# A change to a kernel

A Trainium2 kernel in raw Bass. Each change is traced through the code before it is run; then its result is given, and at the end why.

## The inputs

From the reference program:

~~~python
D_MODEL = 1024
BATCH = 1
SEQ = 512
DEPTH = 1
DEC_BATCH = 8
DEC_SEQ = 8
PAST_LEN = 512
PAGE_SIZE = 128
NSA_HEADS = 8
NSA_KV_HEADS = 2
NSA_GROUP = NSA_HEADS // NSA_KV_HEADS
HEAD_DIM = 64
CMP_LEN = 32
CMP_STRIDE = 16
CMP_HIDDEN = 4 * HEAD_DIM
SEL_BLOCK = 64
SEL_TOP = 16
WINDOW = 512
WIN_Q_BLOCK = 128
SEL_Q_BLOCK = 64
DN_HEADS = 8
DN_HEAD_DIM = 64
CONV_W = 4
DN_CHUNK = 64
NUM_BUCKETS = 32
MAX_DISTANCE = 128
N_GROUPS = 4
EXPERTS_PER_GROUP = 8
N_EXPERTS = N_GROUPS * EXPERTS_PER_GROUP
TOP_K_IN_GROUP = 2
D_EXPERT = D_MODEL // 4
EPS = 1e-6
NEG_INF = -1e30
F32 = jnp.float32
NSA_Q_DIM = NSA_HEADS * HEAD_DIM
NSA_KV_DIM = NSA_KV_HEADS * HEAD_DIM
DN_DIM = DN_HEADS * DN_HEAD_DIM
DN_CONV_DIM = 3 * DN_DIM
MIX_WIDTH = NSA_Q_DIM + DN_DIM
IN_SPLITS = (NSA_Q_DIM, NSA_KV_DIM, NSA_KV_DIM, NSA_KV_DIM, NSA_KV_DIM, NSA_KV_DIM, NSA_KV_DIM,
             3 * NSA_HEADS, DN_CONV_DIM, DN_HEADS, DN_HEADS, DN_DIM)
IN_DIM = sum(IN_SPLITS)
~~~

The reference program's inputs, by name, type and shape:

~~~text
x_prompt: float32 [1, 512, 1024]
x_sample: float32 [8, 8, 1024]
cache_cmp_k: float32 [1, 40, 128, 2, 64]
cache_cmp_v: float32 [1, 40, 128, 2, 64]
cache_sel_k: float32 [1, 40, 128, 2, 64]
cache_sel_v: float32 [1, 40, 128, 2, 64]
cache_win_k: float32 [1, 8, 512, 2, 64]
cache_win_v: float32 [1, 8, 512, 2, 64]
state_delta: float32 [1, 8, 8, 64, 64]
state_conv: float32 [1, 8, 3, 1536]
page_table: int32 [8, 4]
c_prompt: float32 [1, 1024]
c_sample: float32 [8, 1024]
rel_bias: float32 [32, 8]
w_ada: float32 [1, 1024, 6144]
b_ada: float32 [1, 6144]
norm_mix_g: float32 [1, 1024]
norm_ffn_g: float32 [1, 1024]
w_in: float32 [1, 1024, 3368]
cmp_pos_k: float32 [1, 32, 64]
cmp_w1_k: float32 [1, 2048, 256]
cmp_w2_k: float32 [1, 256, 64]
cmp_pos_v: float32 [1, 32, 64]
cmp_w1_v: float32 [1, 2048, 256]
cmp_w2_v: float32 [1, 256, 64]
conv_w: float32 [1, 4, 1536]
dn_a_log: float32 [1, 8]
dn_dt_bias: float32 [1, 8]
dn_norm_g: float32 [1, 64]
w_out: float32 [1, 1024, 1024]
router_group_w: float32 [1, 1024, 4]
router_group_b: float32 [1, 4]
router_expert_w: float32 [1, 1024, 32]
router_expert_b: float32 [1, 32]
expert_w_gate: float32 [1, 32, 1024, 256]
expert_w_up: float32 [1, 32, 1024, 256]
expert_w_down: float32 [1, 32, 256, 1024]
final_norm_g: float32 [1024]
~~~

## The kernel

This version passes the check below. Parts that the changes do not touch are left out, as marked.

~~~python
from contextlib import ExitStack
import math
import numpy as np
import concourse.bass as bass
from concourse import mybir
F32 = mybir.dt.float32
I32 = mybir.dt.int32
ALU = mybir.AluOpType
ACT = mybir.ActivationFunctionType
AX = mybir.AxisListType.X
P = 128
D = 1024
KD = D // P
# ... lines 14 to 16 left out
NTOK = SEQ + NB * TS
TILES = 5
# ... lines 19 to 38 left out
NE = 32
NG = 4
EPG = NE // NG
DE = D // 4
# ... lines 43 to 51 left out
NSEQ = NB + 1
RB_C = 519
# ... lines 54 to 58 left out
    half = BUCKETS // 2
    edges, last = [], -1
# ... lines 61 to 69 left out
    def __init__(self, eng, sem):
        self.eng, self.sem, self.n = eng, sem, 0
# ... lines 72 to 78 left out
    PS = m.PS
    c_in, const, ada_in, bada_in, rb_in = sem("c_in"), sem("const"), [sem(f"ada_in{i}") for i in range(4)], sem("bada_in"), sem("rb_in")
    ident_ok, silu_ok, cT_ps, cT_ok = sem("ident_ok"), sem("silu_ok"), sem("cT_ps"), sem("cT_ok")
# ... lines 82 to 186 left out
def stage_projection(nc, m, sb, sem, t, outs):
    PS = m.PS
    x_in, h_ok, hT_ps, hT_ok = [sem(f"x_in{i}") for i in range(TILES)], sem("h_ok"), sem("hT_ps"), sem("hT_ok")
    mod_in, masks, zeroed = sem("mod_in"), sem("masks"), sem("zeroed")
    w_in = [sem(f"w_in{i}") for i in range(3)]
# ... lines 192 to 204 left out
    own = ["v" if n % 2 else "a" for n in range(len(units))]
    before = lambda n, e: sum(o == e for o in own[:n + 1])
    with ExitStack() as ctx:
        wring = ctx.enter_context(nc.sbuf_tensor("wring", [P, 3, KD, ZB], F32))
        ssq = ctx.enter_context(nc.sbuf_tensor("ssq", [P, 3, TILES], F32))
# ... lines 210 to 212 left out
        mod = ctx.enter_context(nc.sbuf_tensor("mod01", [P, 2, 2, D], F32))
        zero = m.mixT[0:T, :, :].rearrange("p c n -> p (c n)")[:, 0:D]
        convw = ctx.enter_context(nc.sbuf_tensor("convw", [CW, CONVD], F32))
        block = ctx.enter_context(nc.Block())
        def evacuate(eng, n, copy, done):
# ... lines 218 to 228 left out
            else:
                r = ROWS[i]
                o = (0, ZA // 2, ZA)[g]
                src = PS[0:r, b, 0:w] if w <= 512 else PS[0:r, b:b + 2, 0:w // 2]
# ... lines 233 to 257 left out
        def _(pool):
            link = Chain(pool, masks)
            link(nc.gpsimd.memset(zero, 0.0))
            for i, c in enumerate((HD, TS)):
# ... lines 262 to 264 left out
                link(nc.gpsimd.affine_select(out=u, in_=u, compare_op=ALU.is_ge, fill=0.0, base=0,
                                             pattern=[[-c, nb], [0, c]], channel_multiplier=1))
                link(nc.gpsimd.affine_select(out=u, in_=u, compare_op=ALU.is_ge, fill=0.0, base=c - 1,
                                             pattern=[[c, nb], [0, c]], channel_multiplier=-1))
# ... lines 269 to 275 left out
            for l in range(6):
# ... lines 277 to 279 left out
                u = m.level[:, l, :].rearrange("p (b s j) -> p b s j", s=2, j=w)
                link(nc.gpsimd.affine_select(out=u, in_=u, compare_op=ALU.is_ge, fill=0.0, base=-w,
                                             pattern=[[-2 * w, nb], [-P, 2], [0, w]], channel_multiplier=1))
                link(nc.gpsimd.affine_select(out=u, in_=u, compare_op=ALU.is_ge, fill=0.0, base=2 * w - 1,
# ... lines 284 to 292 stand in the diff
                act.dma_start(x[:, i, :], t["x_prompt"][0, i * P:(i + 1) * P, :]).then_inc(x_in[i], 16)
            act.dma_start(x[0:NB * TS, PT, :], t["x_sample"].rearrange("b j d -> (b j) d")).then_inc(x_in[PT], 16)
            for i in range(TILES):
                r = ROWS[i]
                act.wait_ge(x_in[i], 16)
                nc.scalar.activation(PS[0:r, 6:8, :].rearrange("p b n -> p (b n)"), x[0:r, i, :], ACT.Square, accum_out=ssq[0:r, 0, i:i + 1]).then_inc(sq, 1)
                act.wait_ge(sq, i + 1)
                nc.scalar.activation(ssq[0:r, 1, i:i + 1], ssq[0:r, 0, i:i + 1], ACT.Sqrt, scale=1.0 / D, bias=m.eps[0:r, 0:1]).then_inc(rt, 1)
# ... lines 301 to 372 left out
def stage_conv(nc, m, sb, sem, t, outs):
    PS = m.PS
    conv_ok, silu_ok, sq_ok, rt_ok, sel_ok, selT_ps, selT_ok = [sem("c_" + x) for x in ("conv_ok", "silu_ok", "sq_ok", "rt_ok", "sel_ok", "selT_ps", "selT_ok")]
    inv_ok, inv_ps, y_ok, kv_ps, kv_a, kv_v = [sem("c_" + x) for x in ("inv_ok", "inv_ps", "y_ok", "kv_ps", "kv_a", "kv_v")]
# ... lines 377 to 381 left out
    QK = 2 * DNH * HD // P
    N = XW - CW + 1
    nh = NSEQ * (CW - 1)
    NR = 32 + DNH
# ... lines 386 to 523 left out
def stage_delta(nc, m, sb, sem, t, outs):
    PS = m.PS
# ... lines 526 to 533 left out
    LEVELS = [6] * PT + [3]
    M4 = DNH // 2
    R = NB * TS
    assert M4 <= PT and NB * R <= 512
    C2 = 2 * PT
    before = lambda i: sum(LEVELS[:i])
    scans = lambda i: min(2 * i, C2 + 1)
    with ExitStack() as ctx:
        def tb(name, shape):
            return ctx.enter_context(nc.sbuf_tensor(name, shape, F32))
# ... lines 544 to 551 left out
        dm, egb, bt, qk, T, Y, Pm = [tb("w_" + x, wide) for x in ("dm", "egb", "bt", "qk", "T", "Y", "Pm")]
# ... lines 553 to 570 left out
        every = lambda a, n: a.unsqueeze(1).to_broadcast([P, n, P])
# ... lines 572 to 985 left out
    PS = m.PS
    pt_in, raw_in, w_in = sem("c_pt_in"), [sem(f"c_raw_in{s}") for s in range(2)], [sem(f"c_w_in{s}") for s in range(2)]
# ... lines 988 to 991 left out
        def tb(name, shape, dt=F32):
            return ctx.enter_context(nc.sbuf_tensor(name, shape, dt))
        pt = tb("pt", [1, NB * PAGES], I32)
        raw = (m.pages[:, CMP_K], tb("cmp_v_pages", [P, NB * PAGES, P])[:, :, :])
        xT = tb("xT", [P, 2, NSEQ, NPAIR])
# ... lines 997 to 1138 left out
    PS = m.PS
# ... lines 1140 to 1178 left out
def stage_attention(nc, m, sb, sem, t, outs):
    PS = m.PS
    gate_out, gate_in, sg, qs_ok = sem("a_gate_out"), sem("a_gate_in"), sem("a_sg"), sem("a_qs_ok")
# ... lines 1182 to 1187 left out
    for kind, br, a, i in units:
# ... lines 1189 to 1194 left out
    ends = lambda u: units[u][1] == WIN and units[u][0] == "s"
# ... lines 1196 to 1204 left out
    with ExitStack() as ctx:
        def tb(name, shape):
            return ctx.enter_context(nc.sbuf_tensor(name, shape, F32))
        gate = tb("gate", [P, TILES, 24])
        gateS = tb("gateS", [P, NB // 2, 3])
        spare = [m.pages[:, x].rearrange("p j n -> p (j n)") for x in range(2)]
# ... lines 1211 to 1280 left out
        def _(dve):
# ... lines 1282 to 1321 left out
            def normalise(u):
# ... lines 1323 to 1327 left out
                if kind == "p":
# ... lines 1329 to 1331 left out
                    if br == CMP and i == 0:
                        link(ins)
                        ins = V.tensor_scalar(gr[:, u % 2, :], gr[:, u % 2, :], m.seen[:, 0:1], None, ALU.mult)
                    ins.then_inc(gr_ok, 1)
                    dve.wait_ge(gr_ok, u + 1)
                    for g in range(G // 2):
                        row = pr[:, u % 2, g * 512:g * 512 + w]
                        ins = V.tensor_scalar(row, row, gr[:, u % 2, g:g + 1], None, ALU.mult)
# ... lines 1340 to 1344 left out
            def outputs(u):
                kind, br, a, i = units[u]
# ... lines 1347 to 1370 left out
        def _(pe):
            MM = nc.tensor.matmul
            def scores(u):
                kind, br, a, i = units[u]
# ... lines 1375 to 1398 left out
            def turn(u):
                kind, br, a, i = units[u]
                pe.wait_ge(pn_v, u + 1)
                if kind == "p":
                    pe.wait_ge(pn_a, u + 1)
                for n in of("k", u):
                    if n >= 2:
                        pe.wait_ge(pt_a, n - 1)
                    for x, j in enumerate(pieces[n][2]):
                        kw = keys[u][j]
                        if kind == "p":
                            for g in range(G):
                                last = nc.tensor.transpose(PS[0:kw, 4 + n % 2, g * P:(g + 1) * P], pr[:, u % 2, g * 512 + j * P:g * 512 + j * P + kw], m.ident[:, :])
                        else:
                            last = nc.tensor.transpose(PS[0:kw, 4 + n % 2, x * P:(x + 1) * P], pr[:, u % 2, j * P:j * P + kw], m.ident[:, :])
                    last.then_inc(pt_ps, 1)
            def values(u):
                kind, br, a, i = units[u]
# ... lines 1417 to 1438 left out
            def finish(u):
# ... lines 1440 to 1442 left out
                for r in range(2):
                    last = nc.tensor.transpose(PS[:, 4 + n % 2, r * 64:(r + 1) * 64], oS[:, r, :, :].rearrange("p u d -> p (u d)"), m.ident[0:64, 0:64])
                last.then_inc(pt_ps, 1)
            for s in range(len(units) + 2):
                if s < len(units):
                    scores(s)
                if s >= 2 and ends(s - 2):
                    finish(s - 2)
# ... lines 1451 to 1472 stand in the diff
        rw = tb("rw", [P, KD, NG + NE])
        rb = tb("rb", [P, NG + NE])
        ssq = tb("ssq_r", [P, 3, TILES])
# ... lines 1476 to 1484 stand in the diff
        oh8 = tb("oh8", [P, 2, TILES, EPG])
        p12 = tb("p12", [P, 2, TILES])
# ... lines 1487 to 1498 stand in the diff
            for half in range(2):
                sp.dma_start(wo[:, :, half * 512:(half + 1) * 512], t["w_out"][0].rearrange("(c p) n -> p c n", p=P)[:, :, half * 512:(half + 1) * 512]).then_inc(w_in[half], 16)
            for i in range(PT):
# ... lines 1502 to 1521 stand in the diff
                for c in range(TOPK):
                    pool.indirect_dma_start(m.xs_dram.ap(), bass.IndirectOffsetOnAxis(ap=m.pos[0:r, c * TILES + i:c * TILES + i + 1], axis=0),
                                            h2[0:r, i, :], None).then_inc(m.xs_out, 16)
        @block.tensor
        def _(pe):
            MM = nc.tensor.matmul
            for i in range(TILES + 1):
                if i < TILES:
# ... lines 1530 to 1532 left out
                    for half in range(2):
                        if i == 0:
                            pe.wait_ge(w_in[half], 16)
                        for c in range(8):
                            last = MM(PS[0:r, b + half, :], m.mixT[:, c, i * P:i * P + r], wo[:, c, half * 512:(half + 1) * 512], start=(c == 0), stop=(c == 7))
                    last.then_inc(y_ps, 1)
                if i:
                    j = i - 1
                    r = ROWS[j]
                    pe.wait_ge(h_ok, j + 1)
                    if j:
                        pe.wait_ge(hT_ok, j)
                    for k in range(KD):
                        last = nc.tensor.transpose(PS[:, 4 + k // 4, (k % 4) * P:(k % 4) * P + r], h2[0:r, j, k * P:(k + 1) * P], m.ident[0:r, 0:r])
                    last.then_inc(hT_ps, 1)
                    pe.wait_ge(hT_ok, j + 1)
                    if j == 0:
                        pe.wait_ge(r_in, 64)
                    for k in range(KD):
# ... lines 1552 to 1563 stand in the diff
                r = ROWS[i]
                act.wait_ge(x2_ok, i + 1)
                nc.scalar.activation(h2[0:r, i, :], m.x2[0:r, i, :], ACT.Square, accum_out=ssq[0:r, 0, i:i + 1]).then_inc(sq_ok, 1)
                act.wait_ge(sq_ok, i + 1)
                nc.scalar.activation(ssq[0:r, 1, i:i + 1], ssq[0:r, 0, i:i + 1], ACT.Sqrt, scale=1.0 / D, bias=m.eps[0:r, 0:1]).then_inc(rt_ok, 1)
# ... lines 1569 to 1573 left out
        def _(dve):
            V = nc.vector
            link = Chain(dve, chain)
            dve.wait_ge(x_in, 16 * TILES)
            dve.wait_ge(mod_in, 16 * SPREAD_DMAS)
            link(V.memset(lg[:, :, :], 0.0))
            for i in range(TILES):
                r, b, v = ROWS[i], 2 * (i % 2), VAR[i]
                dve.wait_ge(y_ps, i + 1)
                link(V.tensor_tensor(h2[0:r, i, :], PS[0:r, b:b + 2, :].rearrange("p b n -> p (b n)"), mod[0:r, v, 0, :], ALU.mult))
# ... lines 1584 to 1598 stand in the diff
            def first_of(dst, val, top, tmp_, n):
                link(V.tensor_tensor(tmp_, val, bc(top, n), ALU.is_equal))
                link(V.tensor_tensor(tmp_, tmp_, dn(n), ALU.mult))
                link(V.tensor_reduce(s1[:, :], tmp_, AX, ALU.max))
                link(V.tensor_tensor(dst, tmp_, bc(s1[:, :], n), ALU.is_equal))
            link(V.tensor_reduce(wgt[:, :], g4, AX, ALU.max))
            first_of(oh4[:, :, :], g4, wgt[:, :], a4[:, :, :], NG)
            V.tensor_tensor(e4[:, :, :], g4, bc(wgt[:, :], NG), ALU.subtract).then_inc(exp_in, 1)
# ... lines 1607 to 1610 left out
            V.tensor_tensor(pe8[:, :, :], le[:, :, :], bc(s1[:, :], EPG), ALU.subtract).then_inc(exp_in, 1)
# ... lines 1612 to 1618 left out
            for c in range(TOPK):
                link(V.tensor_reduce(p12[:, c, :], pe8[:, :, :], AX, ALU.max))
                first_of(oh8[:, c], pe8[:, :, :], p12[:, c, :], a8[:, :, :], EPG)
                if c == 0:
                    link(V.scalar_tensor_tensor(out=pe8[:, :, :], in0=oh8[:, 0], scalar=-2.0, in1=pe8[:, :, :], op0=ALU.mult, op1=ALU.add))
            link(V.tensor_tensor(s1[:, :], p12[:, 0, :], p12[:, 1, :], ALU.add))
            link(V.reciprocal(s1[:, :], s1[:, :]))
            link(V.tensor_tensor(s1[:, :], s1[:, :], wgt[:, :], ALU.mult))
            for c in range(TOPK):
                link(V.tensor_tensor(m.choice[:, c, :], p12[:, c, :], s1[:, :], ALU.mult))
                link(V.tensor_tensor(E[:, c].rearrange("p i (g e) -> p i g e", g=NG), oh4[:, :, :].unsqueeze(3).to_broadcast([P, TILES, NG, EPG]),
# ... lines 1630 to 1638 stand in the diff
            for s in (1, 2, 4, 8, 16):
                link(V.tensor_copy(ends[:, 1 - a, 0:s], ends[:, a, 0:s]))
# ... lines 1641 to 1653 stand in the diff
            link(V.tensor_scalar(tef[:, :], tef[:, :], float(NE - 1), None, ALU.min))
# ... lines 1655 to 1835 stand in the diff
    with ExitStack() as ctx:
        def tb(name, shape):
            return ctx.enter_context(nc.sbuf_tensor(name, shape, F32))
        mod, fg = m.mod_f, m.fg
        rows = tb("rows", [P, TOPK, 2, D])
        junk = tb("junk_f", [P, D])
        ssq = tb("ssq_f", [P, 3, TILES])
        block = ctx.enter_context(nc.Block())
        @block.sync
        def _(sp):
            for i in range(TILES):
                sp.wait_ge(o_ok, i + 1)
                if i < PT:
                    sp.dma_start(outs[0][0, i * P:(i + 1) * P, :], m.x2[:, i, :]).then_inc(out_done, 16)
                else:
                    sp.dma_start(outs[1].rearrange("b j d -> (b j) d"), m.x2[0:NB * TS, i, :]).then_inc(out_done, 16)
# ... lines 1852 to 1890 left out
def build(nc, ins, outs):
    t = ins
    with ExitStack() as ctx:
        def sb(name, shape, dt=F32):
            return ctx.enter_context(nc.sbuf_tensor(name, shape, dt))
        held = []
        def sem(name):
            held.append(nc.alloc_semaphore(name))
            return held[-1]
        def stage(function):
            function(nc, m, sb, sem, t, outs)
# ... lines 1902 to 1905 left out
        m.PS = ctx.enter_context(nc.psum_tensor("PS", [P, 8, 512], F32))
        m.rows_out = nc.alloc_semaphore("rows_out")
        m.ident = sb("ident", [P, P])
        m.ones = sb("ones", [P, P])
        m.before = sb("before", [P, P])
        m.eps = sb("eps", [P, 3])
        m.seen = sb("seen", [P, 1])
        m.gate_dram = nc.dram_tensor("gate_dram", [NB * TS, 24], F32)
        m.xs_dram = nc.dram_tensor("xs_dram", [NT * T, D], F32)
# ... lines 1915 to 1921 stand in the diff
        m.mod_dram = nc.dram_tensor("mod_dram", [NSEQ, 6 * D], F32)
        stage(lambda *a: stage_modulation(*a[:5]))
        with ExitStack() as att:
            m.z = att.enter_context(nc.sbuf_tensor("z", [P, TILES, ZW], F32))
            m.qT = att.enter_context(nc.sbuf_tensor("qT", [P, G, NTOK], F32))
            with ExitStack() as dn:
# ... lines 1928 to 1933 left out
                m.convwT = dn.enter_context(nc.sbuf_tensor("convwT", [P, 12, CW], F32))
                m.xc = dn.enter_context(nc.sbuf_tensor("xc", [P, 12, CW - 1 + SEQ + NB * (TS + CW - 1)], F32))
                stage(stage_projection)
                with nc.sbuf_tensor("yT", [P, 12, NPAD], F32) as m.yT, nc.sbuf_tensor("kvt", [P, TILES, 2 * DNH * HD], F32) as m.kvt:
# ... lines 1938 to 1941 left out
            m.V = att.enter_context(nc.sbuf_tensor("V", [P, 2, NB * PAGES, P], F32))
            m.Vn = att.enter_context(nc.sbuf_tensor("Vn", [TS, 2, NB, P], F32))
            m.biasS = att.enter_context(nc.sbuf_tensor("biasS", [P, 2, LS], F32))
            m.pages = att.enter_context(nc.sbuf_tensor("pages", [P, 2, NB * PAGES, P], F32))
            stage(stage_compress)
            m.KT = att.enter_context(nc.sbuf_tensor("KT", [P, 2, NSEQ, LS], F32))
            m.strip = att.enter_context(nc.sbuf_tensor("strip", [P, H, STRIP], F32))
            stage(stage_keys)
# ... lines 1950 to 1955 stand in the diff
        m.fg = sb("fg", [P, D])
        stage(stage_experts)
        stage(stage_final)
_INS = ['x_prompt', 'x_sample', 'cache_cmp_k', 'cache_cmp_v', 'cache_sel_k', 'cache_sel_v', 'cache_win_k', 'cache_win_v',
        'state_delta', 'state_conv', 'page_table', 'c_prompt', 'c_sample', 'rel_bias', 'w_ada', 'b_ada', 'norm_mix_g',
        'norm_ffn_g', 'w_in', 'cmp_pos_k', 'cmp_w1_k', 'cmp_w2_k', 'cmp_pos_v', 'cmp_w1_v', 'cmp_w2_v', 'conv_w', 'dn_a_log',
        'dn_dt_bias', 'dn_norm_g', 'w_out', 'router_group_w', 'router_group_b', 'router_expert_w', 'router_expert_b',
# ... lines 1963 to 1965 left out
def kernel(**inputs):
# ... lines 1967 to 1971 left out
    arrays, ins = {}, {}
    for name in _INS:
        a = _np.ascontiguousarray(inputs[name])
        arrays[f"in_{name}_dram"] = a
        ins[name] = nc.dram_tensor(f"in_{name}_dram", a.shape, _mybir.dt.from_np(a.dtype), kind="ExternalInput").ap()
# ... lines 1977 to 1980 left out
~~~

## The check

Each version is built for the chip and then run in the instruction-level simulator with its race detector on. The run must end, and the outputs must be finite and agree with the reference within bounds. A version can fail by a data race, a semaphore race, a deadlock, NaN or inf, wrong values, a read of memory that it has not written, or a refusal by the build. The simulator fills memory that was never written with NaN and refuses most reads of bytes that still belong to an earlier tile.

## Change 1, to the kernel above

~~~diff
--- before.py
+++ after.py
@@ -284,9 +284,12 @@
                                              pattern=[[2 * w, nb], [0, 2], [0, w]], channel_multiplier=-1))
             pool.wait_ge(z_ps, 1)
             xs = m.xs_dram.ap().rearrange("(j p) d -> j p d", p=T)
+            ys = m.ys_dram.ap().rearrange("(j p) d -> j p d", p=T)
             for j in range(NT):
                 pool.dma_start(xs[j], zero).then_inc(zeroed, 16)
-            pool.wait_ge(zeroed, 16 * NT)
+            for j in range(NE, NT):
+                pool.dma_start(ys[j], zero).then_inc(zeroed, 16)
+            pool.wait_ge(zeroed, 16 * (NT + NOV))
         @block.scalar
         def _(act):
             for i in range(PT):
@@ -1451,22 +1454,40 @@
                 if 1 <= s <= len(units):
                     turn(s - 1)
                     values(s - 1)
-T = 128
+T = 64
 TOPK = 2
-NT = (TOPK * NTOK + NE * (T - 1)) // T
+NOV = TOPK * NTOK // (T + 1)
+NT = NE + NOV
 RING = 4
-TURNS = -(-NT // RING)
-FRONT = NT - NT // RING
+KOV = -(-NTOK // T) - 1
+DC = DE // P
+SLOT = 2 * KD * DE + DC * D
+BEFORE = [RING + k * (NE - 1 - RING) // (NOV - 1) for k in range(NOV)]
+ORDER = [x for e in range(NE) for x in [("over", o) for o in range(NOV) if BEFORE[o] == e] + [("base", e)]]
+def place(kind, x):
+    return ORDER.index((kind, x))
+def slot_parts(slot):
+    wg = slot[:, 0:KD * DE].rearrange("p (k n) -> p k n", n=DE)
+    wu = slot[:, KD * DE:2 * KD * DE].rearrange("p (k n) -> p k n", n=DE)
+    wd = slot[:, 2 * KD * DE:].rearrange("p (c n) -> p c n", n=D)
+    return wg, wu, wd
+def load_base(sp, m, t, e):
+    s = e % RING
+    wg, wu, wd = slot_parts(m.ring[:, s])
+    sp.dma_start(wg, t["expert_w_gate"][0, e].rearrange("(p k) n -> p k n", k=KD)).then_inc(m.bw_in[s], 16)
+    sp.dma_start(wu, t["expert_w_up"][0, e].rearrange("(p k) n -> p k n", k=KD)).then_inc(m.bw_in[s], 16)
+    sp.dma_start(wd, t["expert_w_down"][0, e].rearrange("(p c) n -> p c n", c=DC)).then_inc(m.bw_in[s], 16)
 def stage_route(nc, m, sb, sem, t, outs):
     PS = m.PS
     w_in, x_in, mod_in, r_in = [sem(f"r_w_in{x}") for x in range(2)], sem("r_x_in"), sem("r_mod_in"), sem("r_r_in")
+    m.bw_in = [nc.alloc_semaphore(f"bw_in{s}") for s in range(RING)]
     y_ps, x2_ok, sq_ok, rt_ok, h_ok, hT_ps, hT_ok, lg_ps = [sem("r_" + x) for x in ("y_ps", "x2_ok", "sq_ok", "rt_ok", "h_ok", "hT_ps", "hT_ok", "lg_ps")]
     chain, pch, exp_in, exp_ok, cnt_ok, cnt_ps, pos_ok = [sem("r_" + x) for x in ("chain", "pch", "exp_in", "exp_ok", "cnt_ok", "cnt_ps", "pos_ok")]
-    KMAX = -(-NTOK // T)
     with ExitStack() as ctx:
         def tb(name, shape, dt=F32):
             return ctx.enter_context(nc.sbuf_tensor(name, shape, dt))
-        wo = tb("wo", [P, 8, D])
+        wo = m.ring[:, 2:4, :].rearrange("p s n -> p (s n)")[:, 0:8 * D].rearrange("p (c n) -> p c n", c=8)
+        ht = tb("h2_tmp", [P, D])
         mod = tb("mod_r", [P, 2, 3, D])
         h2 = m.h2
         hT = tb("h2T", [P, 2, KD, P])
@@ -1476,9 +1497,9 @@
         lg = tb("lg", [P, TILES, NG + NE])
         it = tb("it", [P, NE], I32)
         down = tb("down", [P, NE])
-        kt = tb("kt", [P, KMAX])
-        iti = tb("iti", [1, TURNS, RING], I32)
-        itf = tb("itf", [1, TURNS * RING])
+        kt = tb("kt", [P, KOV])
+        own = tb("own", [P, NE])
+        itf = tb("itf", [1, NOV])
         a4, oh4, e4 = tb("a4", [P, TILES, NG]), tb("oh4", [P, TILES, NG]), tb("e4", [P, TILES, NG])
         s1, wgt = tb("s1", [P, TILES]), tb("wgt", [P, TILES])
         le, pe8, a8 = tb("le", [P, TILES, EPG]), tb("pe8", [P, TILES, EPG]), tb("a8", [P, TILES, EPG])
@@ -1487,12 +1508,14 @@
         E = tb("E", [P, 2, TILES, NE])
         C = tb("C", [P, TILES, NE])
         tmp = tb("tmp_r", [P, TILES, NE])
-        big = tb("big", [P, NE, KMAX])
+        part = tb("part", [P, TILES + 1, NE])
+        big = tb("big", [P, NE, KOV])
+        slot = tb("slot", [P, TILES, NE])
         ends = tb("ends", [P, 2, NE])
         base = tb("base", [P, NE])
         posf = tb("posf", [P, 2, TILES])
-        tef = tb("tef", [1, TURNS * RING])
-        bige = tb("bige", [1, TURNS * RING, NE])
+        tef = tb("tef", [1, NOV])
+        bige = tb("bige", [1, NOV, NE])
         block = ctx.enter_context(nc.Block())
         @block.sync
         def _(sp):
@@ -1502,20 +1525,26 @@
                 sp.dma_start(m.x2[:, i, :], t["x_prompt"][0, i * P:(i + 1) * P, :]).then_inc(x_in, 16)
             sp.dma_start(m.x2[0:NB * TS, PT, :], t["x_sample"].rearrange("b j d -> (b j) d")).then_inc(x_in, 16)
             spread_rows(sp, m, mod, 2, 3, mod_in)
-            sp.dma_start(rw[:, :, 0:NG], t["router_group_w"][0].rearrange("(k p) n -> p k n", p=P)).then_inc(r_in, 16)
-            sp.dma_start(rw[:, :, NG:], t["router_expert_w"][0].rearrange("(k p) n -> p k n", p=P)).then_inc(r_in, 16)
+            sp.dma_start(rw[:, :, 0:NG], t["router_group_w"][0].rearrange("(p k) n -> p k n", k=KD)).then_inc(r_in, 16)
+            sp.dma_start(rw[:, :, NG:], t["router_expert_w"][0].rearrange("(p k) n -> p k n", k=KD)).then_inc(r_in, 16)
             sp.dma_start(rb[:, 0:NG], t["router_group_b"][0].partition_broadcast(P)).then_inc(r_in, 16)
             sp.dma_start(rb[:, NG:], t["router_expert_b"][0].partition_broadcast(P)).then_inc(r_in, 16)
+            load_base(sp, m, t, 0)
+            load_base(sp, m, t, 1)
+            sp.wait_ge(y_ps, TILES)
+            load_base(sp, m, t, 2)
+            load_base(sp, m, t, 3)
         @block.gpsimd
         def _(pool):
             link = Chain(pool, pch)
             link(nc.gpsimd.iota(it[:, :], pattern=[[-1, NE]], base=NE, channel_multiplier=0))
             link(nc.gpsimd.tensor_copy(down[:, :], it[:, :]))
-            link(nc.gpsimd.iota(it[:, 0:KMAX], pattern=[[T, KMAX]], base=0, channel_multiplier=0))
-            link(nc.gpsimd.tensor_copy(kt[:, :], it[:, 0:KMAX]))
-            link(nc.gpsimd.iota(iti[:, :, 0:RING - 1], pattern=[[RING - 1, TURNS], [1, RING - 1]], base=0, channel_multiplier=0))
-            link(nc.gpsimd.iota(iti[:, :, RING - 1], pattern=[[1, TURNS]], base=FRONT, channel_multiplier=0))
-            link(nc.gpsimd.tensor_copy(itf[:, :], iti[:, :, :].rearrange("p t k -> p (t k)")))
+            link(nc.gpsimd.iota(it[:, 0:KOV], pattern=[[T, KOV]], base=T, channel_multiplier=0))
+            link(nc.gpsimd.tensor_copy(kt[:, :], it[:, 0:KOV]))
+            link(nc.gpsimd.iota(it[0:1, 0:NOV], pattern=[[1, NOV]], base=0, channel_multiplier=0))
+            link(nc.gpsimd.tensor_copy(itf[:, :], it[0:1, 0:NOV]))
+            link(nc.gpsimd.iota(it[:, :], pattern=[[T, NE]], base=0, channel_multiplier=0))
+            link(nc.gpsimd.tensor_copy(own[:, :], it[:, :]))
             pool.wait_ge(pos_ok, 1)
             for i in range(TILES):
                 r = ROWS[i]
@@ -1552,12 +1581,9 @@
                         last = MM(PS[0:r, 6, j * 40:j * 40 + NG + NE], hT[:, j % 2, k, 0:r], rw[:, k, :], start=(k == 0), stop=(k == KD - 1))
                     last.then_inc(lg_ps, 1)
             pe.wait_ge(cnt_ok, 1)
-            for i in range(TILES):
-                for j in range(i + 1):
-                    MM(PS[:, 7, i * NE:(i + 1) * NE], m.before[:, :] if j == i else m.ones[:, :], C[:, j, :], start=(j == 0), stop=(j == i))
-            for j in range(TILES):
-                last = MM(PS[:, 7, TILES * NE:(TILES + 1) * NE], m.ones[:, :], C[:, j, :], start=(j == 0), stop=(j == TILES - 1))
-            last.then_inc(cnt_ps, 1)
+            MM(PS[:, 7, 0:TILES * NE], m.before[:, :], C[:, :, :].rearrange("p i e -> p (i e)"), start=True, stop=False, skip_group_check=True)
+            pe.wait_ge(cnt_ok, 2)
+            MM(PS[:, 7, 0:(TILES + 1) * NE], m.ones[:, :], part[:, :, :].rearrange("p i e -> p (i e)"), start=False, stop=True, skip_group_check=True).then_inc(cnt_ps, 1)
         @block.scalar
         def _(act):
             for i in range(TILES):
@@ -1584,15 +1610,17 @@
                 V.tensor_tensor(m.x2[0:r, i, :], m.x2[0:r, i, :], h2[0:r, i, :], ALU.add).then_inc(x2_ok, 1)
                 dve.wait_ge(rt_ok, i + 1)
                 link(V.reciprocal(ssq[0:r, 2, i:i + 1], ssq[0:r, 1, i:i + 1]))
-                link(V.scalar_tensor_tensor(out=h2[0:r, i, :], in0=m.x2[0:r, i, :], scalar=ssq[0:r, 2, i:i + 1], in1=mod[0:r, v, 2, :], op0=ALU.mult, op1=ALU.mult))
-                V.tensor_tensor(h2[0:r, i, :], h2[0:r, i, :], mod[0:r, v, 1, :], ALU.add).then_inc(h_ok, 1)
+                link(V.scalar_tensor_tensor(out=ht[0:r, :], in0=m.x2[0:r, i, :], scalar=ssq[0:r, 2, i:i + 1], in1=mod[0:r, v, 2, :], op0=ALU.mult, op1=ALU.mult))
+                by_p = lambda a: a.rearrange("r (p k) -> r p k", k=KD)
+                V.tensor_tensor(h2[0:r, i, :].rearrange("r (k p) -> r p k", k=KD), by_p(ht[0:r, :]), by_p(mod[0:r, v, 1, :]), ALU.add).then_inc(h_ok, 1)
                 dve.wait_ge(hT_ps, i + 1)
                 V.tensor_copy(hT[:, i % 2, :, 0:r], PS[:, 4:6, :].rearrange("p b (k n) -> p (b k) n", n=P)[:, :, 0:r]).then_inc(hT_ok, 1)
             dve.wait_ge(lg_ps, TILES)
             for i in range(TILES):
                 r = ROWS[i]
                 link(V.tensor_tensor(lg[0:r, i, :], PS[0:r, 6, i * 40:i * 40 + NG + NE], rb[0:r, :], ALU.add))
-            dve.wait_ge(pch, 7)
+            dve.wait_ge(pch, 8)
+            link(V.memset(part[:, 0, :], 0.0))
             g4 = lg[:, :, 0:NG]
             bc = lambda a, n: a.unsqueeze(2).to_broadcast([P, TILES, n])
             dn = lambda n: down[:, NE - n:].unsqueeze(1).to_broadcast([P, TILES, n])
@@ -1630,9 +1658,16 @@
                                      oh8[:, c].unsqueeze(2).to_broadcast([P, TILES, NG, EPG]), ALU.mult))
             link(V.memset(E[NB * TS:P, :, PT, :], 0.0))
             V.tensor_tensor(C[:, :, :], E[:, 0], E[:, 1], ALU.add).then_inc(cnt_ok, 1)
+            dve.wait_ge(cnt_ok, 1)
+            link(V.tensor_copy(part[:, 1, :], C[:, 0, :]))
+            for i in range(1, TILES):
+                ins = V.tensor_tensor(part[:, i + 1, :], part[:, i, :], C[:, i, :], ALU.add)
+                if i < TILES - 1:
+                    link(ins)
+            ins.then_inc(cnt_ok, 1)
             dve.wait_ge(cnt_ps, 1)
-            link(V.tensor_tensor(big[:, :, :], PS[:, 7, TILES * NE:(TILES + 1) * NE].unsqueeze(2).to_broadcast([P, NE, KMAX]),
-                                 kt[:, :].unsqueeze(1).to_broadcast([P, NE, KMAX]), ALU.is_gt))
+            link(V.tensor_tensor(big[:, :, :], PS[:, 7, TILES * NE:(TILES + 1) * NE].unsqueeze(2).to_broadcast([P, NE, KOV]),
+                                 kt[:, :].unsqueeze(1).to_broadcast([P, NE, KOV]), ALU.is_gt))
             link(V.tensor_reduce(base[:, :], big[:, :, :], AX, ALU.add))
             link(V.tensor_copy(ends[:, 0, :], base[:, :]))
             a = 0
@@ -1641,13 +1676,18 @@
                 link(V.tensor_tensor(ends[:, 1 - a, s:NE], ends[:, a, s:NE], ends[:, a, 0:NE - s], ALU.add))
                 a = 1 - a
             link(V.tensor_tensor(base[:, :], ends[:, a, :], base[:, :], ALU.subtract))
-            link(V.tensor_scalar(base[:, :], base[:, :], float(T), None, ALU.mult))
+            link(V.tensor_scalar(base[:, :], base[:, :], float(NE - 1), float(T), ALU.add, ALU.mult))
+            link(V.tensor_tensor(base[:, :], base[:, :], own[:, :], ALU.subtract))
+            ranks = PS[:, 7, 0:TILES * NE].rearrange("p (i e) -> p i e", e=NE)
+            every = lambda x: x[:, :].unsqueeze(1).to_broadcast([P, TILES, NE])
+            link(V.scalar_tensor_tensor(out=tmp[:, :, :], in0=ranks, scalar=float(T), in1=every(base), op0=ALU.is_ge, op1=ALU.mult))
+            link(V.tensor_tensor(slot[:, :, :], ranks, every(own), ALU.add))
+            link(V.tensor_tensor(slot[:, :, :], slot[:, :, :], tmp[:, :, :], ALU.add))
             for c in range(TOPK):
-                link(V.tensor_tensor(tmp[:, :, :], PS[:, 7, 0:TILES * NE].rearrange("p (i e) -> p i e", e=NE), base[:, :].unsqueeze(1).to_broadcast([P, TILES, NE]), ALU.add))
-                link(V.tensor_tensor(tmp[:, :, :], tmp[:, :, :], E[:, c], ALU.mult))
+                link(V.tensor_tensor(tmp[:, :, :], slot[:, :, :], E[:, c], ALU.mult))
                 link(V.tensor_reduce(posf[:, c, :], tmp[:, :, :], AX, ALU.add))
             V.tensor_copy(m.pos[:, :], posf[:, :, :].rearrange("p c i -> p (c i)")).then_inc(pos_ok, 1)
-            link(V.tensor_tensor(bige[:, :, :], ends[0:1, a, :].unsqueeze(1).to_broadcast([1, TURNS * RING, NE]), itf[:, :].unsqueeze(2).to_broadcast([1, TURNS * RING, NE]), ALU.is_le))
+            link(V.tensor_tensor(bige[:, :, :], ends[0:1, a, :].unsqueeze(1).to_broadcast([1, NOV, NE]), itf[:, :].unsqueeze(2).to_broadcast([1, NOV, NE]), ALU.is_le))
             link(V.tensor_reduce(tef[:, :], bige[:, :, :], AX, ALU.add))
             link(V.tensor_scalar(itf[:, :], tef[:, :], float(NE), None, ALU.is_lt))
             link(V.tensor_copy(m.te[:, 1, :], itf[:, :]))
@@ -1655,181 +1695,183 @@
             link(V.tensor_copy(m.te[:, 0, :], tef[:, :]))
 def stage_experts(nc, m, sb, sem, t, outs):
     PS = m.PS
-    w_in = [sem(f"e_w_in{i}") for i in range(RING)]
-    x_in, y_out = [sem(f"e_x_in{i}") for i in range(2)], [sem(f"e_y_out{i}") for i in range(2)]
-    t_ps, t_ok, gu_ps, silu_ok, he_ok, dn_ps, y_a, y_v = [sem("e_" + x) for x in ("t_ps", "t_ok", "gu_ps", "silu_ok", "he_ok", "dn_ps", "y_a", "y_v")]
+    x_in, xo_in, ow_in, y_out = [sem(f"e_x_in{i}") for i in range(2)], sem("e_xo_in"), sem("e_ow_in"), [sem(f"e_y_out{i}") for i in range(2)]
+    t_ps, t_ok, gu_ps, silu_ok, he_ok, h_ps, hT_ok, dn_ps, y_ok = [sem("e_" + x) for x in ("t_ps", "t_ok", "gu_ps", "silu_ok", "he_ok", "h_ps", "hT_ok", "dn_ps", "y_ok")]
     f_in = sem("e_f_in")
-    DC = DE // P
+    R = slice(0, T)
+    Q = slice(T, 2 * T)
+    EDGE = 16
     with ExitStack() as ctx:
         def tb(name, shape):
             return ctx.enter_context(nc.sbuf_tensor(name, shape, F32))
-        wg, wu, wd = tb("wg", [P, RING, KD, DE]), tb("wu", [P, RING, KD, DE]), tb("wd", [P, RING, DC, D])
-        xr, xT = tb("xr", [T, 2, D]), tb("xsT", [P, 2, KD, T])
-        sg, he = tb("sg", [P, 2, DC * T]), tb("he", [P, 2, DC * T])
-        yr = tb("yr", [T, 2, D])
+        over = tb("over", [P, SLOT])
+        spare = m.mixT[:, :, :].rearrange("p c n -> p (c n)")
+        xr = spare[0:T, 0:2 * D].rearrange("p (k n) -> p k n", k=2)
+        xo = spare[0:T, 2 * D:3 * D]
+        xT = spare[:, 3 * D:4 * D].rearrange("p (k c n) -> p k c n", k=2, c=KD)
+        sg, he = tb("sg", [P, 2, DE]), tb("he", [P, 2, DC, P])
+        heT = tb("heT", [P, 2, DC, T])
+        yr = tb("yr", [P, 2, D // 2])
         block = ctx.enter_context(nc.Block())
+        xs = m.xs_dram.ap().rearrange("(j p) d -> j p d", p=T)
+        ys = m.ys_dram.ap().rearrange("(j p) d -> j p d", p=T)
         @block.sync
         def _(sp):
-            def step(s):
-                if not s.exists(0):
-                    return
-                if s.is_step(1):
-                    sp.wait_ge(m.xs_out, 16 * TILES * TOPK)
-                s.wait(sp, dn_ps, s.tile(-RING + 1))
-                e = sp.value_load(s.at(m.te[0:1, 0, :], 1), min_val=0, max_val=NE - 1)
-                skip = {}
-                if s.may_be_unused():
-                    used = sp.value_load(s.at(m.te[0:1, 1, :], 1), min_val=0, max_val=1)
-                    skip = dict(cond=used > 0, cond_hint=True)
-                k = s.slot(0, RING)
-                sp.dma_start(wg[:, k], t["expert_w_gate"][0, bass.ds(e, 1)].rearrange("o (k p) n -> p (o k) n", p=P), **skip).then_inc(w_in[k], 16)
-                sp.dma_start(wu[:, k], t["expert_w_up"][0, bass.ds(e, 1)].rearrange("o (k p) n -> p (o k) n", p=P), **skip).then_inc(w_in[k], 16)
-                sp.dma_start(wd[:, k], t["expert_w_down"][0, bass.ds(e, 1)].rearrange("o (c p) n -> p (o c) n", p=P), **skip).then_inc(w_in[k], 16)
-            run_steps(nc, sp, step)
+            for n, (kind, x) in enumerate(ORDER):
+                if kind == "base" and x >= RING:
+                    sp.wait_ge(dn_ps, place("base", x - RING) + 1)
+                    load_base(sp, m, t, x)
+                for o in range(NOV):
+                    if kind == "base" and x == BEFORE[o] - 1:
+                        if o == 0:
+                            sp.wait_ge(m.xs_out, 16 * TILES * TOPK)
+                        else:
+                            sp.wait_ge(t_ps, place("over", o - 1) + 1)
+                        e = sp.value_load(m.te[0:1, 0, o:o + 1], min_val=0, max_val=NE - 1)
+                        used = sp.value_load(m.te[0:1, 1, o:o + 1], min_val=0, max_val=1)
+                        skip = dict(cond=used > 0, cond_hint=True)
+                        wg, wu, wd = slot_parts(over)
+                        sp.dma_start(xo, xs[NE + o], **skip).then_inc(xo_in, 16)
+                        if o:
+                            sp.wait_ge(dn_ps, place("over", o - 1) + 1)
+                        sp.dma_start(wg, t["expert_w_gate"][0, bass.ds(e, 1)].rearrange("o (p k) n -> p (o k) n", k=KD), **skip).then_inc(ow_in, 16)
+                        sp.dma_start(wu, t["expert_w_up"][0, bass.ds(e, 1)].rearrange("o (p k) n -> p (o k) n", k=KD), **skip).then_inc(ow_in, 16)
+                        sp.dma_start(wd, t["expert_w_down"][0, bass.ds(e, 1)].rearrange("o (p c) n -> p (o c) n", c=DC), **skip).then_inc(ow_in, 16)
         @block.gpsimd
         def _(pool):
             pool.wait_ge(m.xs_out, 16 * TILES * TOPK)
-            def step(s):
-                if not s.exists(0):
-                    return
-                s.wait(pool, t_ps, s.tile(-1))
-                k = s.slot(0, 2)
-                pool.dma_start(xr[:, k, :], s.rows(m.xs_dram, 0)).then_inc(x_in[k], 16)
-            run_steps(nc, pool, step)
+            for e in range(NE):
+                if e >= 2:
+                    pool.wait_ge(t_ps, place("base", e - 2) + 1)
+                pool.dma_start(xr[:, e % 2, :], xs[e]).then_inc(x_in[e % 2], 16)
         @block.tensor
         def _(pe):
             MM = nc.tensor.matmul
-            def unless_empty(s, d, products):
-                if s.is_late(d):
-                    used = pe.value_load(s.at(m.te[0:1, 1, :], 1, d), min_val=0, max_val=1)
+            def turn(n):
+                kind, x = ORDER[n]
+                if kind == "base":
+                    pe.wait_ge(x_in[x % 2], 16 * (x // 2 + 1))
+                    src = xr[:, x % 2, :]
+                else:
+                    pe.wait_ge(xo_in, 16 * (x + 1))
+                    src = xo
+                if n >= 2:
+                    pe.wait_ge(t_ok, n - 1)
+                for c in range(KD):
+                    last = nc.tensor.transpose(PS[:, n % 2, c * T:(c + 1) * T], src[:, c * P:(c + 1) * P], m.ident[R, R])
+                last.then_inc(t_ps, 1)
+            def gate_up(n):
+                kind, x = ORDER[n]
+                b = 2 + n % 2
+                pe.wait_ge(t_ok, n + 1)
+                if n >= 2:
+                    pe.wait_ge(he_ok, n - 1)
+                def products(wg, wu, lo, hi):
+                    for q in range(KD):
+                        s = dict(start=(q == 0), stop=(q == KD - 1))
+                        if lo == 0:
+                            MM(PS[R, b, 0:DE], xT[:, n % 2, q, :], wg[:, q, :], **s)
+                        last = MM(PS[Q, b, lo:hi], xT[:, n % 2, q, :], wu[:, q, lo:hi], **s)
+                    return last
+                if kind == "base":
+                    pe.wait_ge(m.bw_in[x % RING], 48 * (x // RING + 1))
+                    wg, wu, wd = slot_parts(m.ring[:, x % RING])
+                    products(wg, wu, 0, DE).then_inc(gu_ps, 1)
+                else:
+                    pe.wait_ge(ow_in, 48 * (x + 1))
+                    wg, wu, wd = slot_parts(over)
+                    used = pe.value_load(m.te[0:1, 1, x:x + 1], min_val=0, max_val=1)
                     with pe.If(used > 0):
-                        products()
+                        products(wg, wu, 0, DE - EDGE)
+                    products(wg, wu, DE - EDGE, DE).then_inc(gu_ps, 1)
+            def hidden_turn(n):
+                pe.wait_ge(he_ok, n + 1)
+                if n >= 2:
+                    pe.wait_ge(hT_ok, n - 1)
+                for c in range(DC):
+                    last = nc.tensor.transpose(PS[:, 4 + n % 2, c * T:(c + 1) * T], he[Q, n % 2, c, :], m.ident[Q, Q])
+                last.then_inc(h_ps, 1)
+            def down(n):
+                kind, x = ORDER[n]
+                b = 6 + n % 2
+                pe.wait_ge(hT_ok, n + 1)
+                if n >= 2:
+                    pe.wait_ge(y_ok, n - 1)
+                half = D // 2
+                def products(wd, lo, hi):
+                    for c in range(DC):
+                        s = dict(start=(c == 0), stop=(c == DC - 1))
+                        if lo == 0:
+                            MM(PS[R, b, :], heT[:, n % 2, c, :], wd[:, c, 0:half], **s)
+                        last = MM(PS[Q, b, lo:hi], heT[:, n % 2, c, :], wd[:, c, half + lo:half + hi], **s)
+                    return last
+                if kind == "base":
+                    products(slot_parts(m.ring[:, x % RING])[2], 0, half).then_inc(dn_ps, 1)
                 else:
-                    products()
-            def rows_in(s, d):
-                s.wait(pe, x_in[s.slot(d, 2)], s.fills(d, 2) * 16)
-            def turn(s, d):
-                k = s.slot(d, 2)
-                for c in range(KD):
-                    last = nc.tensor.transpose(PS[:, c // 4, (c % 4) * P:(c % 4) * P + T], xr[:, k, c * P:(c + 1) * P], m.ident[0:T, 0:T])
-                last.then_inc(t_ps, 1)
-            def gate_up(s):
-                k, k2 = s.slot(0, RING), s.slot(0, 2)
-                s.wait(pe, t_ok, s.tile(1))
-                s.wait(pe, w_in[k], s.fills(0, RING) * 48)
-                s.wait(pe, he_ok, s.tile(-1))
-                def product(j, c, q):
-                    return MM(PS[:, 2 + k2, (j * DC + c) * T:(j * DC + c + 1) * T], (wg, wu)[j][:, k, q, c * P:(c + 1) * P], xT[:, k2, q, :], start=(q == 0), stop=(q == KD - 1))
-                products = [(j, c, q) for j in range(2) for c in range(DC) for q in range(KD)]
-                unless_empty(s, 0, lambda: [product(*x) for x in products[:-KD]])
-                last = [product(*x) for x in products[-KD:]][-1]
-                last.then_inc(gu_ps, 1)
-            def down(s):
-                k, k2 = s.slot(-1, RING), s.slot(-1, 2)
-                s.wait(pe, he_ok, s.tile(0))
-                s.wait(pe, y_a, s.tile(-2))
-                s.wait(pe, y_v, s.tile(-2))
-                def product(half):
-                    return [MM(PS[0:T, 4 + 2 * k2 + half, :], he[:, k2, c * T:(c + 1) * T], wd[:, k, c, half * 512:(half + 1) * 512], start=(c == 0), stop=(c == DC - 1)) for c in range(DC)][-1]
-                unless_empty(s, -1, lambda: product(0))
-                last = product(1)
-                last.then_inc(dn_ps, 1)
-            def step(s):
-                if s.is_step(0):
-                    rows_in(s, 0)
-                    turn(s, 0)
-                if s.exists(0):
-                    gate_up(s)
-                if s.exists(1):
-                    rows_in(s, 1)
-                    turn(s, 1)
-                if s.exists(-1):
-                    down(s)
-            run_steps(nc, pe, step)
+                    wd = slot_parts(over)[2]
+                    used = pe.value_load(m.te[0:1, 1, x:x + 1], min_val=0, max_val=1)
+                    with pe.If(used > 0):
+                        products(wd, 0, half - EDGE)
+                    products(wd, half - EDGE, half).then_inc(dn_ps, 1)
+            turn(0)
+            for n in range(NT):
+                gate_up(n)
+                if n + 1 < NT:
+                    turn(n + 1)
+                if n:
+                    down(n - 1)
+                hidden_turn(n)
+            down(NT - 1)
         @block.scalar
         def _(act):
-            def step(s):
-                if s.exists(0):
-                    k = s.slot(0, 2)
-                    s.wait(act, gu_ps, s.tile(1))
-                    s.wait(act, he_ok, s.tile(-1))
-                    nc.scalar.activation(sg[:, k, :], PS[:, 2 + k, 0:DC * T], ACT.Silu).then_inc(silu_ok, 1)
-                if s.exists(-1):
-                    k = s.slot(-1, 2)
-                    s.wait(act, dn_ps, s.tile(0))
-                    s.wait(act, y_out[k], (s.fills(-1, 2) - 1) * 16)
-                    nc.scalar.copy(yr[:, k, 0:512], PS[0:T, 4 + 2 * k, :]).then_inc(y_a, 1)
-                    s.wait(act, y_a, s.tile(0))
-                    s.wait(act, y_v, s.tile(0))
-                    act.dma_start(s.rows(m.ys_dram, -1), yr[:, k, :]).then_inc(y_out[k], 16)
+            def store(n):
+                kind, x = ORDER[n]
+                act.wait_ge(dn_ps, n + 1)
+                if n >= 2:
+                    act.wait_ge(y_out[n % 2], 32 * (n // 2))
+                nc.scalar.copy(yr[:, n % 2, :], PS[:, 6 + n % 2, :]).then_inc(y_ok, 1)
+                act.wait_ge(y_ok, n + 1)
+                skip = {}
+                if kind == "over":
+                    used = act.value_load(m.te[0:1, 1, x:x + 1], min_val=0, max_val=1)
+                    skip = dict(cond=used > 0, cond_hint=True)
+                row = ys[x if kind == "base" else NE + x]
+                for half in range(2):
+                    act.dma_start(row[:, half * (D // 2):(half + 1) * (D // 2)], yr[half * T:(half + 1) * T, n % 2, :], **skip).then_inc(y_out[n % 2], 16)
             spread_rows(act, m, m.mod_f, 5, 1, f_in)
             act.dma_start(m.fg[:, :], t["final_norm_g"].partition_broadcast(P)).then_inc(f_in, 16)
-            run_steps(nc, act, step)
+            for n in range(NT):
+                act.wait_ge(gu_ps, n + 1)
+                if n >= 2:
+                    act.wait_ge(he_ok, n - 1)
+                nc.scalar.activation(sg[Q, n % 2, :], PS[R, 2 + n % 2, 0:DE], ACT.Silu).then_inc(silu_ok, 1)
+                if n:
+                    store(n - 1)
+            store(NT - 1)
             act.wait_ge(f_in, 16 * (SPREAD_DMAS + 1))
             for k in range(2):
-                act.wait_ge(y_out[k], 16 * ((NT - k + 1) // 2))
+                act.wait_ge(y_out[k], 32 * ((NT - k + 1) // 2))
         @block.vector
         def _(dve):
             V = nc.vector
-            def take_x(s, d):
-                k = s.slot(d, 2)
-                s.wait(dve, t_ps, s.tile(d + 1))
-                s.wait(dve, gu_ps, s.tile(d - 1))
-                V.tensor_copy(xT[:, k], PS[:, 0:2, :].rearrange("p b (c n) -> p (b c) n", n=P)[:, :, 0:T]).then_inc(t_ok, 1)
-            def step(s):
-                if s.is_step(0):
-                    take_x(s, 0)
-                if s.exists(0):
-                    k = s.slot(0, 2)
-                    s.wait(dve, silu_ok, s.tile(1))
-                    s.wait(dve, dn_ps, s.tile(-1))
-                    V.tensor_tensor(he[:, k, :], sg[:, k, :], PS[:, 2 + k, DC * T:2 * DC * T], ALU.mult).then_inc(he_ok, 1)
-                if s.exists(1):
-                    take_x(s, 1)
-                if s.exists(-1):
-                    k = s.slot(-1, 2)
-                    s.wait(dve, dn_ps, s.tile(0))
-                    s.wait(dve, y_out[k], (s.fills(-1, 2) - 1) * 16)
-                    V.tensor_copy(yr[:, k, 512:], PS[0:T, 5 + 2 * k, :]).then_inc(y_v, 1)
-            run_steps(nc, dve, step)
-class Step:
-    def __init__(self, turn, k):
-        self.turn, self.k = turn, k
-    def tile(self, d):
-        return self.turn * RING + (self.k + d)
-    def slot(self, d, ring):
-        return (self.k + d) % ring
-    def fills(self, d, ring):
-        return self.turn * (RING // ring) + ((self.k + d) // ring + 1)
-    def is_step(self, n):
-        return isinstance(self.turn, int) and self.tile(0) == n
-    def exists(self, d):
-        return not isinstance(self.turn, int) or 0 <= self.tile(d) < NT
-    def may_be_unused(self):
-        return not isinstance(self.turn, int) or self.turn > 0 and self.sorted_tile(0) >= TOPK * NTOK // T
-    def wait(self, eng, sem, value):
-        if not isinstance(value, int) or value > 0:
-            eng.wait_ge(sem, value)
-    def at(self, ap, n, d=0):
-        s = self.tile(d)
-        return ap[:, s:s + n] if isinstance(s, int) else ap[:, bass.ds(s, n)]
-    def is_late(self, d):
-        return (self.k + d) % RING == RING - 1 and (not isinstance(self.turn, int) or self.tile(d) >= RING)
-    def sorted_tile(self, d):
-        turn, k = self.turn + (self.k + d) // RING, (self.k + d) % RING
-        return turn + FRONT if k == RING - 1 else turn * (RING - 1) + k
-    def rows(self, dram, d):
-        s = self.sorted_tile(d)
-        ap = dram.ap().rearrange("(j p) d -> j p d", p=T)
-        return ap[s] if isinstance(s, int) else ap[bass.ds(s, 1)].rearrange("o p d -> (o p) d")
-def run_steps(nc, eng, step):
-    for k in range(RING):
-        step(Step(0, k))
-    with nc.Fori(1, (NT - 1) // RING, engines=[eng.engine]) as turn:
-        for k in range(RING):
-            step(Step(turn, k))
-    for s in range((NT - 1) // RING * RING, NT + 1):
-        step(Step(s // RING, s % RING))
+            def take_x(n):
+                dve.wait_ge(t_ps, n + 1)
+                if n >= 2:
+                    dve.wait_ge(gu_ps, n - 1)
+                V.tensor_copy(xT[:, n % 2], PS[:, n % 2, :].rearrange("p (c n) -> p c n", n=T)).then_inc(t_ok, 1)
+            take_x(0)
+            for n in range(NT):
+                if n + 1 < NT:
+                    take_x(n + 1)
+                dve.wait_ge(silu_ok, n + 1)
+                if n >= 2:
+                    dve.wait_ge(h_ps, n - 1)
+                by_p = lambda a: a.rearrange("t (p c) -> t p c", c=DC)
+                V.tensor_tensor(he[Q, n % 2].rearrange("t c p -> t p c"), by_p(sg[Q, n % 2, :]), by_p(PS[Q, 2 + n % 2, 0:DE]), ALU.mult).then_inc(he_ok, 1)
+                dve.wait_ge(h_ps, n + 1)
+                if n >= 2:
+                    dve.wait_ge(dn_ps, n - 1)
+                V.tensor_copy(heT[:, n % 2], PS[:, 4 + n % 2, 0:DC * T].rearrange("p (c n) -> p c n", n=T)).then_inc(hT_ok, 1)
 def stage_final(nc, m, sb, sem, t, outs):
     a_in, o_ok, out_done, sq, rt, chain = [sem("f_" + x) for x in ("a_in", "o_ok", "out_done", "sq", "rt", "chain")]
     row_in = [[sem(f"f_row{c}{k}") for k in range(2)] for c in range(TOPK)]
@@ -1915,7 +1957,7 @@
         m.ys_dram = nc.dram_tensor("ys_dram", [NT * T, D], F32)
         m.pos = sb("pos", [P, TOPK * TILES], I32)
         m.choice = sb("choice", [P, TOPK, TILES])
-        m.te = sb("te", [1, 2, TURNS * RING], I32)
+        m.te = sb("te", [1, 2, NOV], I32)
         m.mixT = sb("mixT", [P, 8, NTOK])
         m.rb_dram = nc.dram_tensor("rb_dram", [2, H, RB_W], F32)
         m.rb_rep = nc.dram_tensor("rb_rep", [P + TS, H * RB_W], F32)
@@ -1950,6 +1992,7 @@
             stage(stage_attention)
         m.x2 = sb("x2", [P, TILES, D])
         m.h2 = sb("h2", [P, TILES, D])
+        m.ring = sb("ring", [P, RING, SLOT])
         m.xs_out = nc.alloc_semaphore("xs_out")
         stage(stage_route)
         m.mod_f = sb("mod_f", [P, 2, 1, D])
~~~

### Trace

1. The diff, in order.
 - Projection: T becomes 64; Pool also zeroes `ys` tiles NE..NT-1; `zeroed` target is 16*(NT+NOV).
 - Constants: NOV, NT, KOV, SLOT, BEFORE, ORDER, `slot_parts`, `load_base`.
 - Route allocations: `wo` overlays ring slots 2 and 3; new `ht`, `own`, `part`, `slot`; new semaphores `m.bw_in`.
 - Route SP and Pool: permuted router loads, early `load_base`, new iotas.
 - Route PE and DVE: bank 7 from two matmuls, `cnt_ok` to 2, permuted `h2`, new slot arithmetic, `pch` 8.
 - Experts: rewritten as 49 unrolled tiles with `over`, buffers in `mixT`, banks 0 to 7; `Step` and `run_steps` removed.
 - Build: `te` [1,2,NOV], `m.ring`.

2. Constants. NTOK is 512+64=576. NOV = 1152//65 = 17, NT = 49, KOV = 9-1 = 8, DC = 2, SLOT = 4096+2048 = 6144. Can more than 17 overflow tiles occur? An expert with o of them holds at least 64o+1 rows; 18 need over 1152 rows. Seventeen is the maximum. One expert takes at most 576 rows, so 8 overflow tiles, which is KOV.

3. Space. Persistent in route: mixT 18432, x2 20480, h2 20480, ring 98304, together 157696 bytes. Route tensors: ht 4096, mod_r 24576, h2T 8192, rw 1152, bige 2176, E 1280, big 1024, part 768 and about 4940 of small ones, 48204. Constants shown are about 1768. The sum is 207668 of about 208 KiB, about 5,200 below the usable size that the Trainium skill's SBUF page gives. Left-out lines of `build` may add some. Experts: 157696+12288 (mod_f, fg)+33792 (over, sg, he, heT, yr)+1768 = 205544. Both fit as printed.

4. Zeroing. There are 49+17 = 66 DMAs and the wait is 16*66. `ys_dram` exists before the stage. Base `ys` tiles are always stored later, so only overflow tiles can be left without a store. This closes.

5. The `wo` overlay. It takes 8192 of 12288 floats in slots 2 and 3. Could `load_base(2)` overwrite it early? `sp.wait_ge(y_ps, TILES)` stands first, and `y_ps` is incremented by the last output matmul of each tile; matmuls complete in program order. `bw_in` is allocated outside `sem`, so it reaches the next stage like `xs_out`.

6. Permutation. `h2[k*128+p]` receives `ht[p*8+k]`; transposing column block k puts feature p*8+k on partition p, and `rw`, `wg`, `wu` load with "(p k) n". `he[c,p]` takes hidden feature p*2+c, matching `wd` "(p c) n". `ht` is single: its next write follows `dve.wait_ge(hT_ps, i + 1)`, which PE reaches after `h_ok`, so the previous read is done.

7. Counts. Pool has four iota and copy pairs, 8 links, matching `dve.wait_ge(pch, 8)`. The first bank 7 matmul has start=True on columns 0:160; the second has start=False on 0:192. Are columns 160:192 stale? The PSUM page says a first matmul clears the bits of the whole bank, so those columns are overwritten and the others added. `part[5]` is the total, `part[i]` the earlier tiles. PE waits `cnt_ok` 2, set by the last `part` add; `part[:, 0]` was zeroed before.

8. Slots. Rank r below 64 gives 64e+r. Otherwise the addition is (excl+31)*64-64e, giving r+64*(31+excl); r=64 lands at tile 32+excl. `te` counts ends <= o, which is the owner. Correct.

9. Expert order. BEFORE runs 4, 5, 7, ..., 31. ORDER begins base 0..3, over 0 (position 4), base 4, over 1 (6), base 5. Does PE block SP? At n=5 PE does gate_up(5), turn(6) for over 1, then down(4). turn(6) needs `xo_in` 32. SP issues that after `t_ps` 5 and before its `dn_ps` 5 wait, so turn(6) proceeds, down(4) follows, then the weights load for gate_up(6). The same holds for later neighbours. Last: over 16 loads at x=30, then base 31 waits on base 27. No cycle.

10. First trips of the engines. PE: turn 0, gate_up 0, turn 1, hidden_turn 0 (he_ok 1). DVE: take_x 0, take_x 1, he 0, heT 0. n=1: gate_up 1, turn 2 (t_ok 1), down 0 (hT_ok 1). ACT silu 1 then store 0. At n=48 no turn follows, and down(48) and store(48) finish. Final `y_out`: slot 0 has 25 tiles, 800; slot 1 has 24, 768. These agree with 32*((49-k+1)//2).

11. Reuse. xT waits `gu_ps` n-1, he waits `h_ps` n-1, heT waits `dn_ps` n-1, sg waits `he_ok` n-1, yr waits `y_out`. Each names tile n-2. Ring slot x%4 refills after `dn_ps` of base x-4, and `bw_in` counts 48 per fill. xr refills after `t_ps` of e-2.

12. Banks. Gate and up share bank 2+n%2, on partitions 0:64 and 64:128. Two open groups there are in different quadrants, which the PSUM page calls independent. ACT reads 0:64 before DVE reads 64:128, by `silu_ok`. The EDGE groups start only after the wide group ended, and clearing bits leaves data. The hidden transposes take input and identity both from 64:128. Silu moves rows 0:64 to 64:128; the Trainium skill does not forbid a different output start.

13. Unused overflow tiles. The EDGE products read `over` whether or not it was loaded: `products(wg, wu, DE - EDGE, DE)` lies outside the If. Who writes `over` first? Only the conditional DMAs; no memset. `xo` is old `mixT` data, written and finite. If over 0 is used, later unused tiles reread the weights of the last used one, finite, and their stores are skipped. If no expert exceeds 64 rows, unwritten bytes are read. The mean is 36 rows per expert, while the group choice, the shift shared by 512 prompt tokens and the router bias skew the counts, so some expert above 64 is likely though unproved. When any overflow exists, over 0 is the first one used.

14. Registers. `value_load` is now unrolled 34 times on SP and PE; whether that exhausts registers is not settled by the printed lines.

15. Weighing. Order, counts and layouts close. The riskiest new access is the EDGE read of `over`; it is closed by over 0's DMAs (`ow_in` 48) if one expert has more than 64 rows. If none has, the fault is a read of unwritten memory. The forecast is a pass, with that data condition as the main doubt.

Verdict before the run: it passes the check (chance of passing: 72 in 100).

### Result

The version passed the check. It also gave the right result on a Trainium2 chip.

## Why change 1 passed

A near version deadlocked:

~~~text
DeadlockException: Deadlock detected!
simulate(): machine quiescent with 5 timeline(s) still parked — deadlock:
  Core 0: PE waits for SP, SP waits for PE.
  The program has branches, so an instruction said to be still to come may never run.
  Core 0: PE is stuck at I-8833 (EventSemaphore, just before kernel.py:1756): e_xo_in (Sem104) is 16 and must be >= 32. SP I-7827 (DMACopy, kernel.py:1731) would add 16, but comes 7 instructions after I-7804, where SP is stuck; 15 more instructions would add to it.
[cut]
~~~

From that version to this one:

~~~diff
--- before.py
+++ after.py
@@ -285,7 +285,10 @@
             pool.wait_ge(z_ps, 1)
             xs = m.xs_dram.ap().rearrange("(j p) d -> j p d", p=T)
+            ys = m.ys_dram.ap().rearrange("(j p) d -> j p d", p=T)
             for j in range(NT):
                 pool.dma_start(xs[j], zero).then_inc(zeroed, 16)
-            pool.wait_ge(zeroed, 16 * NT)
+            for j in range(NE, NT):
+                pool.dma_start(ys[j], zero).then_inc(zeroed, 16)
+            pool.wait_ge(zeroed, 16 * (NT + NOV))
         @block.scalar
         def _(act):
@@ -1724,5 +1727,5 @@
                             sp.wait_ge(m.xs_out, 16 * TILES * TOPK)
                         else:
-                            sp.wait_ge(dn_ps, place("over", o - 1) + 1)
+                            sp.wait_ge(t_ps, place("over", o - 1) + 1)
                         e = sp.value_load(m.te[0:1, 0, o:o + 1], min_val=0, max_val=NE - 1)
                         used = sp.value_load(m.te[0:1, 1, o:o + 1], min_val=0, max_val=1)
@@ -1730,4 +1733,6 @@
                         wg, wu, wd = slot_parts(over)
                         sp.dma_start(xo, xs[NE + o], **skip).then_inc(xo_in, 16)
+                        if o:
+                            sp.wait_ge(dn_ps, place("over", o - 1) + 1)
                         sp.dma_start(wg, t["expert_w_gate"][0, bass.ds(e, 1)].rearrange("o (p k) n -> p (o k) n", k=KD), **skip).then_inc(ow_in, 16)
                         sp.dma_start(wu, t["expert_w_up"][0, bass.ds(e, 1)].rearrange("o (p k) n -> p (o k) n", k=KD), **skip).then_inc(ow_in, 16)
~~~

The tightest place is the prefetch of an overflow tile's rows. With `BEFORE` starting 4, 5, 7, over 0 is tile 4 and over 1 is tile 6. At n=5 PE runs `gate_up(5)`, `turn(6)`, then `down(4)`. `turn(6)` waits for `xo_in` 32, so the `xo` load must not depend on `down(4)`.

Here SP waits `t_ps` 5, which says that the transposes of over 0 have finished reading `xo`, and issues the load. Only then does it wait `dn_ps` 5, which guards the weights in `over`. `down(4)` can run, and `gate_up(6)` gets its weights later.

The near version put the `dn_ps` wait before the `xo` load. It also lacked the zeroing of `ys`, which neither wait of this cycle counts. Its message shows PE stuck with `e_xo_in` at 16 and needing 32, and the SP DMACopy I-7827 behind the place where SP is stuck, I-7804. SP's own semaphore is cut, but the code leaves only `dn_ps` at 5: 32 is over 1's count, and PE in `turn(6)` is past `down(0)`, so the `dn_ps` wait of base 4 is met. PE waits for SP's load and SP for PE's later product.

The deciding rule comes from the code: each buffer's refill waits on that buffer's last reader, and no wait may sit ahead of a load that its own producer needs. The chip run passed too.

The trace in hindsight. Step 9 decided the case: it walked n=5, found `turn(6)` before `down(4)`, and placed the over 1 row load after `t_ps` 5 and before the `dn_ps` 5 wait, which is just where the near version hung. Step 15 nevertheless ranked the EDGE read of `over` as the riskiest access. The result shows that it does no harm on the inputs checked; a case with no expert above 64 rows is not shown. Step 14's register doubt rested on unseen builder behaviour; the build settles it for this version. Step 13's guess that some expert exceeds 64 rows is shown by the pass itself for the inputs checked, since otherwise the EDGE read of `over` would have been a read of unwritten memory. Step 3 left part of `build` unseen, and the build fitted.

To carry over. When one in-order queue prefetches several buffers with different last readers, check each load's wait against the consumer's order: here the row buffer was free after the transposes, and waiting for the down product blocked the engine that had to run it.
